# A change to a kernel

A Trainium2 kernel in raw Bass. Each change is traced through the code before it is run; then its result is given, and at the end why.

## The inputs

From the reference program:

~~~python
D_MODEL = 1024
BATCH = 1
SEQ = 256
DEPTH = 2
N_MEM = 256
D_FF = 2816
EPS = 1e-6
GLA_HEADS = 4
GLA_DK = D_MODEL // 2 // GLA_HEADS
GLA_DV = D_MODEL // GLA_HEADS
GLA_GATE_RANK = 16
GLA_GATE_TAU = 16.0
GLA_CHUNK = 64
MLA_HEADS = 8
MLA_Q_RANK = 384
MLA_KV_RANK = 256
MLA_NOPE = 128
MLA_ROPE = 64
MLA_DV = 128
ROPE_BASE = 10000.0
Q_BLOCK = 128
MEM_HEADS = 4
MEM_DH = 128
MEM_Q_WIDTH = MEM_HEADS * MEM_DH
MIX_WIDTH = D_MODEL + MEM_Q_WIDTH
GLA_WIDTHS = (GLA_HEADS * GLA_DK, GLA_HEADS * GLA_DK, GLA_HEADS * GLA_DV,
              GLA_GATE_RANK, GLA_HEADS * GLA_DV, MEM_Q_WIDTH)
GLA_IN = sum(GLA_WIDTHS)
GLA_SPLITS = tuple(int(c) for c in np.cumsum(GLA_WIDTHS)[:-1])
MLA_WIDTHS = (MLA_Q_RANK, MLA_KV_RANK, MLA_ROPE, MEM_Q_WIDTH)
MLA_IN = sum(MLA_WIDTHS)
MLA_SPLITS = tuple(int(c) for c in np.cumsum(MLA_WIDTHS)[:-1])
N_GLA = (DEPTH + 1) // 2
N_MLA = DEPTH // 2
HEAD_DIM = 64
N_TOK_HEADS = 12
N_KV_HEADS = 3
GQA_GROUP = N_TOK_HEADS // N_KV_HEADS
def setup_inputs(seed=0):
    out = dict(first_inputs(seed))
    for name, value in second_inputs(seed + 1).items():
        if name != "x":
            out[name + "_2"] = value
    return out
def setup_inputs(seed=0):
    import zlib
    import numpy as np
    out = dict(_drawn_inputs(seed))
    spreads = {}
    factors = {'ffn1_norm': 2.892,
     'ffn2_norm': 3.92,
     'mem_norm': 8.0,
     'memq_norm': 8.0,
     'memk_norm': 8.0,
     'gla_out_norm': 4.428,
     'mla_q_norm': 8.0,
     'mla_kv_norm': 7.179,
     'mla_qn_norm': 8.0,
     'mla_qr_norm': 8.0,
     'mla_kn_norm': 8.0,
     'mla_kr_norm': 8.0,
     'mem_norm_g_2': 6.487,
     'g_mix_post_2': 20.883,
     'attn_sink_2': 64.0,
     'qk_norm_g_2': 38.906,
     'g_ffn_pre_2': 10.334,
     'g_ffn_post_2': 22.27}
    for name, (base, spread) in spreads.items():
        noise = np.random.default_rng([zlib.crc32(name.encode()), seed]).standard_normal(out[name].shape)
        drawn = base * np.exp(spread * noise) if base else spread * noise
        out[name] = __import__('jax').numpy.asarray(drawn.astype(out[name].dtype))
    for name, factor in factors.items():
        out[name] = (out[name] * factor).astype(out[name].dtype)
    return out
~~~

## The kernel

This version passes the check below. Parts that the changes do not touch are left out, as marked.

~~~python
from contextlib import ExitStack
import numpy as np
import concourse.bass as bass
from concourse import mybir
ALU = mybir.AluOpType
ACT = mybir.ActivationFunctionType
F32 = mybir.dt.float32
F32R = mybir.dt.float32r
U32 = mybir.dt.uint32
AX_X = mybir.AxisListType.X
P = 128
S = 256
TT = S // P
D = 1024
KD = D // P
# ... lines 16 to 19 left out
NB = 4
RAW, RING, LEAD = 3, 6, 3
GH, GDK, GDV, GC, GTAU, GRANK = 4, 128, 256, 64, 16.0, 16
MH, NOPE, ROPE, MDV, QR, KVR = 8, 128, 64, 128, 384, 256
XH, XD = 4, 128
CW = QR + KVR + ROPE
QH, KH, HD = 12, 3, 64
# ... lines 27 to 32 stand in the diff
    return np.cos(ang), np.sin(ang)
# ... lines 34 to 41 left out
    cc, sc = rotation(pos % 64, HD // 2, 10000.0)
# ... lines 43 to 88 left out
    at, col, index = {}, 0, {"act": 0, "dve": 0}
# ... lines 90 to 94 left out
STAT, STAT_W = statistics()
# ... lines 96 to 116 left out
        self.w, self.units, self.turn = w, [], {}
    def rows(self, m, per=1):
        k, c = m.shape
        tiles = m.reshape(k // P, P, c)
# ... lines 121 to 125 left out
    def columns(self, m):
        u = np.zeros((P, KD, P), np.float32)
        u[:, :, :m.shape[1]] = m.reshape(KD, P, -1).transpose(1, 0, 2)
        self.units.append(u.reshape(P, UNIT))
    def norm(self, *_):
        pass
# ... lines 132 to 184 left out
def build(nc, units, x_in, mem_in, mem2_in, const_in, gain_in, row_in, alpha_in, post_in, out):
    NU = units.shape[0]
    with ExitStack() as ctx:
        def sb(name, shape, dt=F32):
            return ctx.enter_context(nc.sbuf_tensor(name, shape, dt))
        def sem(name):
            return ctx.enter_context(nc.semaphore(name))
        ps = ctx.enter_context(nc.psum_tensor("ps", [P, 8, 512], F32))
        ps_y = ps[:, 0:4, :].rearrange("p (t j) c -> p t (j c)", t=TT)
# ... lines 194 to 197 left out
        rows = sb("rows", [P, TT, D])
        junk = sb("junk", [P, D])
        act_hi = sb("act_hi", [P, 12, S], F32R)
        act_lo = sb("act_lo", [P, 12, S], F32R)
        sil = sb("sil", [P, 2, S])
        hid = sb("hid", [P, 2, S])
# ... lines 204 to 206 left out
        prob = sb("prob", [P, NB, TT, S])
        probT = sb("probT", [P, 2, TT, S])
        kmT = sb("kmT", [P, 4, S])
        vm = sb("vm", [P, TT, 512])
# ... lines 211 to 216 stand in the diff
        row = sb("row", [P, ROW_W])
        alpha = sb("alpha", [GRANK, 512])
        lowT = sb("lowT", [GRANK, S])
        decay = sb("decay", [P, 4 * GH])
        sums = sb("sums", [P, STAT_W])
# ... lines 222 to 227 stand in the diff
        es = sb("es", [P, NB, TT])
# ... lines 229 to 231 left out
        ident = c_("ident")
        def a_(at, n):
            return arena[:, at:at + n]
        def stat(name, t=rstd):
            _, _, _, col, cols, _ = STAT[name]
            return t[:, col:col + cols]
        raw_landed = [sem(f"raw_landed{n}") for n in range(RAW)]
        x_landed = sem("x_landed")
# ... lines 240 to 244 left out
        unit_used = sem("unit_used")
        ss_act = sem("ss_act")
        ss_dve = sem("ss_dve")
        mean_ready = sem("mean_ready")
        rstd_ready = sem("rstd_ready")
        half_ready = sem("half_ready")
        rows_ready = sem("rows_ready")
        turned = sem("turned")
        turn_hi = sem("turn_hi")
        turn_taken = sem("turn_taken")
# ... lines 255 to 260 stand in the diff
        hid_lo_ready = sem("hid_lo_ready")
# ... lines 262 to 275 left out
        junked = sem("junked")
        out_landed = sem("out_landed")
        block = ctx.enter_context(nc.Block())
        G_Q, G_K, G_A, G_B, G_C, G_QI, G_KJ, G_QX, G_KD, G_V = (1024 * n for n in range(10))
        G_KDT, G_S, G_STATE, G_R = 0, 1024, 2048, 5120
        M_QN, M_QR, M_KN, M_KR, M_C, M_Q = 0, 2048, 3072, 5120, 5376, 6784
        B_P, B_QT, B_KD, B_KT = 0, 2816, 4352, 5120
# ... lines 283 to 285 left out
        g_v, g_r = arena3(G_V, TT, 1024), arena3(G_R, TT, 1024)
# ... lines 287 to 289 left out
        m_c = arena3(M_C, TT, CW)
        m_q = arena3(M_Q, TT, MH * (NOPE + ROPE))
        m_kv = arena3(M_Q, TT, MH * (NOPE + MDV))
        m_qnT, m_qrT, m_knT, m_krT = (arena3(M_QN, MH, S), arena3(M_QR, MH // 2, S), arena3(M_KN, MH, S),
                                      a_(M_KR, S))
        b_p, b_qT, b_kT = arena3(B_P, TT, INW), arena3(B_QT, QH // 2, S), arena3(B_KT, KH, S)
# ... lines 296 to 335 left out
        def turn_tiles(src, n, width=P):
            return [[src[:, t, k * width:(k + 1) * width] for t in range(TT)] for k in range(n)]
        @block.sync
        def _(sp):
# ... lines 340 to 349 left out
            with sp.Fori(1, loops + 1) as i:
                for k in range(RING):
                    sp.wait_ge(lo_ready, i * RING + (k - RAW + 1))
                    sp.dma_start(raw[:, k % RAW, :],
                                 units[bass.ds(i * RING + k, 1)].rearrange("o p c -> p (o c)")
                                 ).then_inc(raw_landed[k % RAW], 16)
# ... lines 356 to 363 stand in the diff
            class Stages:
                posts = xs = 0
                def stats(self, *names):
                    for name in names:
                        n, index, who, col, cols, mean = STAT[name]
                        pool.wait_ge(ss_act if who == "act" else ss_dve, index)
                        nc.gpsimd.tensor_scalar(means[:, col:col + cols], sums[:, col:col + cols], 1.0 / mean, EPS,
                                                ALU.mult, ALU.add).then_inc(mean_ready, 1)
                        pool.wait_ge(mean_ready, n)
                        nc.gpsimd.tensor_tensor(rstd[:, col:col + cols], means[:, col:col + cols],
                                                minus_half[:, 0:cols], ALU.pow).then_inc(rstd_ready, 1)
                def load_memory(self, src):
                    pool.dma_start(mem_rows, src).then_inc(mem_landed, 16)
                def norm_beside_memory(self, name, _g, _k, m):
                    self.stats(name)
                def norm(self, name, *_):
# ... lines 380 to 385 stand in the diff
                def end(self, end):
                    if end.startswith(("post", "fpost")):
                        pool.wait_ge(x_ready, self.xs)
                        pool.dma_start(gpost[:], post_in[self.posts:self.posts + 1, :].partition_broadcast(P)
# ... lines 390 to 396 stand in the diff
                    self.stats("memk1", "cq", "ckv", "kr", "qn", "qr", "kn")
# ... lines 398 to 401 left out
                def out(self, _n, end):
                    self.end(end)
                def gqa(self, b):
# ... lines 405 to 413 stand in the diff
            act.dma_start(row[:], row_in.partition_broadcast(P)).then_inc(params_landed, 16)
            act.dma_start(alpha[:], alpha_in).then_inc(params_landed, 16)
# ... lines 416 to 423 stand in the diff
                    act.wait_ge(act_step, self.steps)
                def projected(self, n):
                    self.used += n
                    act.wait_ge(unit_used, self.used)
                def split(self, n):
                    for _ in range(n):
                        u = self.u
                        if u >= NU:
                            return
                        act.wait_ge(raw_landed[u % RAW], 16 * (u // RAW + 1))
                        if u >= RING:
                            act.wait_ge(unit_used, u - RING + 1)
                        nc.scalar.activation(whi[:, u % RING, :], raw[:, u % RAW, :], ACT.Copy).then_inc(hi_ready, 1)
                        self.u += 1
# ... lines 438 to 446 left out
                def squares(self, name, src):
                    for t, s_ in enumerate(src):
                        n, col = STAT[name][1], STAT[name][3]
                        self.square(s_, sums[:, col + t:col + t + 1], t == len(src) - 1)
                def square(self, src, total_, last):
                    if self.junked:
                        act.wait_ge(junked, self.junked)
                    ins = nc.scalar.activation(junk[:, 0:src.shape[-1]], src, ACT.Square, accum_out=total_)
                    ins.then_inc(junked, 1)
                    self.junked += 1
# ... lines 457 to 477 stand in the diff
                    self.squares(name, [x[:, t, :] for t in range(TT)])
                    self.split(4)
# ... lines 480 to 500 left out
                        self.take_hi(range(at, at + 4), 4)
                def ffn(self, name, g, k, end, m=None):
                    if self.u == 0:
                        act.wait_ge(params_landed, 80)
# ... lines 505 to 518 stand in the diff
                    def two_chunks(i, left=RING):
                        for cc in range(2):
                            for k3 in range(3):
                                if 3 * cc + k3 >= left:
                                    continue
                                u = u0 + 3 * cc + k3
                                act.wait_ge(raw_landed[u % RAW], i * (16 * RING // RAW) + 16 * (u // RAW + 1))
# ... lines 526 to 532 stand in the diff
                    for i in range(loops, (CH - 2) // 2):
                        two_chunks(i, NU - u0 - i * RING)
# ... lines 535 to 540 left out
                    self.end(end)
# ... lines 542 to 549 stand in the diff
                    self.end(end)
                def gla(self):
                    self.split(9)
                    self.projected(9)
                    nc.scalar.activation(a_(G_Q, 1024), ps[:, 0:2, :].rearrange("p a b -> p (a b)"), ACT.Copy,
                                         scale=GDK ** -0.5).then_inc(evac_act, 1)
# ... lines 556 to 563 left out
                    for dst, src, sc in ((G_QI, G_A, 1), (G_KJ, G_A, -1), (G_QX, G_B, 1), (G_KD, G_C, 1)):
                        nc.scalar.activation(a_(dst, 1024), a_(src, 1024), ACT.Exp,
                                             scale=sc / GTAU).then_inc(gla_act, 1)
                    self.projected(8)
# ... lines 568 to 575 stand in the diff
                    for t in range(TT):
# ... lines 577 to 581 left out
                    self.take_hi([at + k % 2 for k in range(KD)], 0)
# ... lines 583 to 613 stand in the diff
                    n, base = len(jobs), self.jobs
                    for s in range(n + 5):
                        if 1 <= s <= n:
                            j, job = s - 1, jobs[s - 1]
                            act.wait_ge(top_ready, base + j + 1)
# ... lines 619 to 642 left out
        def _(dve):
            V = nc.vector
            class Stages:
                u = used = g = th = ea = xs = gu = jobs = rr = steps = posts = 0
                def step(self, ins):
                    ins.then_inc(dve_step, 1)
                    self.steps += 1
                    dve.wait_ge(dve_step, self.steps)
# ... lines 651 to 653 left out
                def split(self, n):
                    for _ in range(n):
                        u = self.u
                        if u >= NU:
                            return
                        dve.wait_ge(hi_ready, u + 1)
                        V.tensor_tensor(wlo[:, u % RING, :], raw[:, u % RAW, :], whi[:, u % RING, :].bitcast(F32),
                                        ALU.subtract).then_inc(lo_ready, 1)
                        self.u += 1
# ... lines 663 to 674 left out
                def take(self, dsts):
                    for pair in pairs(dsts):
                        self.g += 1
                        dve.wait_ge(turned, self.g)
                        for n, (d, col) in enumerate(pair):
                            src = ps[:, 6 + (self.g - 1) % 2, n * S:(n + 1) * S]
                            if col is None:
                                ins = V.tensor_copy(d, src)
                            else:
                                ins = V.tensor_scalar(d, src, gain[:, col:col + 1], None, ALU.mult)
                        ins.then_inc(turn_taken, 1)
                def scaled(self, name, src):
                    n, _, _, col, _, _ = STAT[name]
                    dve.wait_ge(rstd_ready, n)
# ... lines 689 to 703 stand in the diff
                    n, _, _, col, cols, _ = STAT[name]
# ... lines 705 to 745 left out
                def ffn(self, name, g, k, end, m=None):
                    if self.u == 0:
                        dve.wait_ge(params_landed, 80)
                        dve.wait_ge(x_landed, 16)
                    self.norm(name, g, k)
                    if self.u == 0:
# ... lines 752 to 768 stand in the diff
                    u0 = self.u
                    def two_chunks(i, left=RING):
                        for cc in range(2):
                            for k3 in range(3):
                                u = u0 + 3 * cc + k3
                                if 3 * cc + k3 < left:
                                    dve.wait_ge(hi_ready, i * RING + (u + 1))
                                    V.tensor_tensor(wlo[:, u % RING, :], raw[:, u % RAW, :],
                                                    whi[:, u % RING, :].bitcast(F32),
# ... lines 778 to 783 stand in the diff
                        two_chunks(i)
# ... lines 785 to 794 left out
                def end(self, end):
                    dve.wait_ge(unit_used, self.used)
                    if self.xs == 0:
# ... lines 798 to 824 stand in the diff
                    self.end(end)
                def gla(self):
# ... lines 827 to 829 left out
                    V.tensor_copy(lowT[:], ps[0:GRANK, 4, 0:S]).then_inc(gla_dve, 1)
                    V.tensor_copy(a_(G_K, 1024), ps[:, 2:4, :].rearrange("p a b -> p (a b)")).then_inc(evac_dve, 1)
# ... lines 832 to 873 left out
                    for n in range(3):
                        dve.wait_ge(gla_pe, 3 + n)
                        for h in range(GH):
                            if n == 0:
                                ins = V.tensor_copy(g_state[:, h, 0, :], u4[:, h, :])
                            else:
                                ins = V.scalar_tensor_tensor(out=g_state[:, h, n, :], in0=g_state[:, h, n - 1, :],
                                                             scalar=decay[:, 4 * h + n:4 * h + n + 1],
# ... lines 882 to 889 stand in the diff
                    for t in range(TT):
# ... lines 891 to 904 left out
                def rotate(self, v, heads, half, cos, sin):
# ... lines 906 to 912 left out
                    self.step(V.tensor_tensor(d_, v[:, :, 1, :], cb, ALU.mult))
                    V.tensor_tensor(v[:, :, 0, :], a, b, ALU.subtract)
# ... lines 915 to 923 stand in the diff
                        for t in range(TT):
                            ins = V.tensor_scalar(rows[:, t, a:b], m_c[:, t, a:b], rstd[:, col + t:col + t + 1],
                                                  None, ALU.mult)
# ... lines 927 to 934 stand in the diff
                    self.square_sums("qn", qn, MH, NOPE, rows)
# ... lines 936 to 939 left out
                    n, _, _, col, _, _ = STAT["kr"]
# ... lines 941 to 955 left out
                    self.step(ins)
                    V.tensor_copy(m_c[:, 1, 0:512], rows[:, 1, 0:512]).then_inc(rows_ready, 1)
# ... lines 958 to 965 stand in the diff
                    self.scale_heads("kn", kn, kn, MH, NOPE).then_inc(rows_ready, 1)
# ... lines 967 to 976 stand in the diff
# ... lines 977 to 1002 left out
                def attention(self, jobs):
                    n, base = len(jobs), self.jobs
                    for s in range(n + 5):
# ... lines 1006 to 1017 left out
                                V.tensor_scalar(top[:, j % NB, :], inv[:, j % NB, :], -job["scale"], None,
                                                ALU.mult).then_inc(top_ready, 1)
                            else:
                                self.step(V.tensor_scalar(inv[:, j % NB, :], inv[:, j % NB, :], job["scale"], job["sink"],
                                                          ALU.mult, ALU.max))
# ... lines 1023 to 1035 left out
                        if s >= 5:
                            j, job = s - 5, jobs[s - 5]
                            a, m = job["rows"]
                            dve.wait_ge(head_hi, base + j + 1)
# ... lines 1040 to 1044 left out
        @block.tensor
# ... lines 1046 to 1052 stand in the diff
                    self.u += 1
                    return u % RING
                def banks_free(self):
                    if self.ea:
                        pe.wait_ge(evac_act, self.ea)
                    if self.ed:
                        pe.wait_ge(evac_dve, self.ed)
                    if self.xs:
                        pe.wait_ge(x_ready, self.xs)
                def turn(self, tiles):
                    for pair in pairs(tiles):
                        self.g += 1
                        if self.g > 2:
                            pe.wait_ge(turn_taken, self.g - 2)
                        for n, tile in enumerate(pair):
                            for t in range(TT):
                                at = n * S + t * P
                                ins = T.transpose(ps[:, 6 + (self.g - 1) % 2, at:at + P], tile[t], ident)
                        ins.then_inc(turned, 1)
                def ready_rows(self, n):
                    self.rr += n
# ... lines 1074 to 1082 stand in the diff
                    pieces = [(a, min(width, a + 512)) for a in range(0, width, 512)]
                    for k in range(n_kt):
                        if k in between:
                            between[k]()
                        if k % per == 0:
                            slot = self.unit()
                        w0 = (k % per) * width
                        first, last = k == 0, k == n_kt - 1
                        for t in range(TT):
                            tok = slice(t * P, (t + 1) * P)
                            hi, lo = act_hi[:, kt0 + k, tok], act_lo[:, kt0 + k, tok]
                            for a_part, w_part, s0, s1 in ((hi, whi, True, False), (hi, wlo, False, False),
                                                           (lo, whi, False, True)):
                                for j, (a, b) in enumerate(pieces):
                                    ins = T.matmul(ps[:, 2 * t + j, 0:b - a], a_part,
                                                   w_part[:, slot, w0 + a:w0 + b],
                                                   start=first and s0, stop=last and s1)
                        if k % per == per - 1 or last:
                            ins.then_inc(unit_used, 1)
# ... lines 1102 to 1127 left out
                def ffn(self, name, g, k_, end, m=None):
                    if self.u == 0:
# ... lines 1130 to 1147 stand in the diff
                        for t in range(TT):
                            tok = slice(t * P, (t + 1) * P)
                            for h_part, w_part, s0, s1 in ((hid_hi, whi, True, False), (hid_hi, wlo, False, False),
                                                           (hid_lo, whi, False, True)):
                                for j in range(2):
                                    ins = T.matmul(ps[:, 2 * t + j, :], h_part[:, c % 2, tok],
                                                   w_part[:, slot, j * 512:(j + 1) * 512],
# ... lines 1155 to 1162 stand in the diff
                    u += 5
# ... lines 1164 to 1170 stand in the diff
                    if m is not None:
                        self.turn_memory(m, 1)
# ... lines 1173 to 1187 stand in the diff
                    for m in range(2 * GH + 1):
                        slot = self.unit()
                        out_ = ps[:, m // 2, (m % 2) * S:(m % 2 + 1) * S]
# ... lines 1191 to 1257 left out
                def mla(self):
# ... lines 1259 to 1278 left out
                    self.ready_rows(1)
# ... lines 1280 to 1285 stand in the diff
                        self.memory_keys(2)
                    self.project(KD, INW - 1024, 2)
# ... lines 1288 to 1294 left out
                def attention(self, jobs):
# ... lines 1296 to 1298 left out
                    for s in range(n + 4):
# ... lines 1300 to 1318 left out
                        if s >= 4:
                            j, job = s - 4, jobs[s - 4]
                            pe.wait_ge(probT_ready, base + j + 1)
                            if j >= 2:
                                pe.wait_ge(head_lo, base + j - 1)
# ... lines 1324 to 1326 left out
                                               start=k == 0, stop=k == TT - 1)
# ... lines 1328 to 1334 stand in the diff
def kernel(**inputs):
# ... lines 1336 to 1345 left out
    rows = np.concatenate([w["mla_qr_norm"].ravel(), w["mla_kr_norm"].ravel(), w["qk_norm_g_2"].ravel(),
                           w["attn_sink_2"].ravel()])[None]
# ... lines 1348 to 1362 left out
~~~

## The check

Each version is built for the chip and then run in the instruction-level simulator with its race detector on. The run must end, and the outputs must be finite and agree with the reference within bounds. A version can fail by a data race, a semaphore race, a deadlock, NaN or inf, wrong values, a read of memory that it has not written, or a refusal by the build. The simulator fills memory that was never written with NaN and refuses most reads of bytes that still belong to an earlier tile.

## Change 1, to the kernel above

~~~diff
--- before.py
+++ after.py
@@ -27,6 +27,7 @@
 QW, KW, MW = QH * HD, KH * HD, 4 * HD
 INW = QW + 2 * KW + MW
 MASKED = -1e30
+HALF = [slice(0, 512), slice(512, D)]
 def rotation(pos, dims, theta):
     inv = (1.0 / theta ** (np.arange(0, dims, 2, dtype=np.float32) / np.float32(dims))).astype(np.float32)
     ang = pos.astype(np.float32)[:, None] * inv[None, :]
@@ -211,6 +212,9 @@
         qm = sb("qm", [P, TT, 512])
         km = qm
         qmT = sb("qmT", [P, 4, S])
+        diag = prob[:, 0].rearrange("p t s -> p (t s)")[:, 0:S]
+        inv_rms = prob[:, 1, 0, :]
+        scaled = prob[:, 2:4]
         gpost = sb("gpost", [P, D])
         const = sb("const", [P, CONST_W])
         gain = sb("gain", [P, GAIN_W])
@@ -222,6 +226,7 @@
         means = sb("means", [P, STAT_W])
         rstd = sb("rstd", [P, STAT_W])
         minus_half = sb("minus_half", [P, 32])
+        ones = sb("ones", [P, P])
         top = sb("top", [P, NB, TT])
         total = sb("total", [P, NB, TT])
         inv = sb("inv", [P, NB, TT])
@@ -255,6 +260,10 @@
         evac_act = sem("evac_act")
         evac_dve = sem("evac_dve")
         x_ready = sem("x_ready")
+        diag_ready = sem("diag_ready")
+        scaled_ready = sem("scaled_ready")
+        post_row = sem("post_row")
+        post_square = sem("post_square")
         sil_ready = sem("sil_ready")
         hid_ready = sem("hid_ready")
         hid_hi_ready = sem("hid_hi_ready")
@@ -356,8 +365,13 @@
             for u in range((loops + 1) * RING, NU):
                 sp.wait_ge(lo_ready, u - RAW + 1)
                 load(u, u % RAW)
+            for n in range(2):
+                sp.wait_ge(x_ready, XS - 1 + n)
+                sp.dma_start(out[:, :, HALF[n]], x[:, :, HALF[n]]).then_inc(out_landed, 16)
+            sp.wait_ge(out_landed, 32)
         @block.gpsimd
         def _(pool):
+            nc.gpsimd.memset(ones[:], 1.0)
             nc.gpsimd.memset(minus_half[:], -0.5).then_inc(half_ready, 1)
             pool.wait_ge(half_ready, 1)
             pool.dma_start(mem_rows, mem_in).then_inc(mem_landed, 16)
@@ -380,6 +394,11 @@
                     self.stats(name)
                 def ffn(self, name, _g, _k, end, m=None):
                     self.stats(name)
+                    pool.wait_ge(rstd_ready, STAT[name][0])
+                    r = stat(name)
+                    for t in range(TT):
+                        ins = nc.gpsimd.tensor_scalar(diag[:, t * P:(t + 1) * P], ident, r[:, t:t + 1], None, ALU.mult)
+                    ins.then_inc(diag_ready, 1)
                     if m is not None:
                         self.stats(f"mem{m}")
                     self.end(end)
@@ -390,7 +409,7 @@
                                        ).then_inc(post_landed, 16)
                         self.posts += 1
                         self.stats(end)
-                    self.xs += 1
+                    self.xs += 2
                 def gla(self):
                     self.stats("memk0", "gla")
                 def mla(self):
@@ -405,9 +424,6 @@
                     if b == 1:
                         self.stats("bqk")
             model(Stages())
-            pool.wait_ge(x_ready, XS)
-            pool.dma_start(out, x[:]).then_inc(out_landed, 16)
-            pool.wait_ge(out_landed, 16)
         @block.scalar
         def _(act):
             act.dma_start(const[:, P:], const_in[:, P:]).then_inc(params_landed, 16)
@@ -416,8 +432,7 @@
             class Stages:
                 u = used = 0
                 g = th = 0
-                pd = xs = gu = hd = rs = jobs = mems = steps = 0
-                junked = 0
+                xs = gu = jobs = steps = junked = posts = 0
                 def step(self, ins):
                     ins.then_inc(act_step, 1)
                     self.steps += 1
@@ -457,21 +472,19 @@
                     if last:
                         act.wait_ge(junked, self.junked)
                         nc.scalar.nop().then_inc(ss_act, 1)
-                def norm(self, name, g, k, src=None):
-                    if src is None:
-                        src = x
-                        if self.xs:
-                            act.wait_ge(x_ready, self.xs)
-                        else:
-                            act.wait_ge(x_landed, 16)
-                    self.squares(name, [src[:, t, :] for t in range(TT)])
+                def norm(self, name, g, k):
                     at = GAIN_AT[g] + k
                     self.take_hi(range(at, at + KD), 0)
-                def project(self, units_, dst, width):
+                    self.squares(name, [x[:, t, :] for t in range(TT)])
+                def project(self, units_, dst, name=None):
                     self.split(units_)
                     self.projected(units_)
+                    scale = 1.0
+                    if name is not None:
+                        act.wait_ge(rstd_ready, STAT[name][0])
+                        scale = stat(name)[:, 0:1]
                     for a, b, d in dst:
-                        ins = nc.scalar.activation(d[:, 0, :], ps_y[:, 0, a:b], ACT.Copy)
+                        ins = nc.scalar.activation(d[:, 0, :], ps_y[:, 0, a:b], ACT.Copy, scale=scale)
                     ins.then_inc(evac_act, 1)
                 def norm_beside_memory(self, name, g, k, m):
                     act.wait_ge(x_ready, self.xs)
@@ -505,14 +518,14 @@
                     self.norm(name, g, k)
                     if self.u == 0:
                         self.split(LEAD)
-                    def chunk(c, i, i2, base, used):
-                        act.wait_ge(unit_used, i * RING + used)
-                        nc.scalar.activation(sil[:, c % 2, :], ps[:, 4 + c % 2, 0:S], ACT.Silu).then_inc(sil_ready, 1)
+                    def chunk(c, i2, base):
+                        act.wait_ge(scaled_ready, base + 1 + i2)
+                        nc.scalar.activation(sil[:, c % 2, :], scaled[:, c % 2, 0, :], ACT.Silu).then_inc(sil_ready, 1)
                         act.wait_ge(hid_ready, base + 1 + i2)
                         nc.scalar.activation(hid_hi[:, c % 2, :], hid[:, c % 2, :], ACT.Copy).then_inc(hid_hi_ready, 1)
                     for c in range(2):
                         self.split(2 + c)
-                        chunk(c, 0, 0, self.gu + c, self.used + 2 + 2 * c)
+                        chunk(c, 0, self.gu + c)
                         if c == 1 and m is not None:
                             self.turn_memory(m, 0)
                     u0 = self.u
@@ -526,7 +539,7 @@
                                 act.wait_ge(unit_used, i * RING + (u - RING + 1))
                                 nc.scalar.activation(whi[:, u % RING, :], raw[:, u % RAW, :],
                                                      ACT.Copy).then_inc(hi_ready, 1)
-                            chunk(cc, i, i * 2, self.gu + 2 + cc, self.used + 5 + 3 * cc + 2)
+                            chunk(cc, i * 2, self.gu + 2 + cc)
                     loops = min((CH - 2) // 2, (NU - u0) // RING)
                     with act.Fori(0, loops) as i:
                         two_chunks(i)
@@ -542,8 +555,15 @@
                 def end(self, end):
                     if end.startswith(("post", "fpost")):
                         act.wait_ge(unit_used, self.used)
-                        self.squares(end, [ps_y[:, t, :] for t in range(TT)])
-                    self.xs += 1
+                        _, _, _, col, _, _ = STAT[end]
+                        for t in range(TT):
+                            act.wait_ge(*((junked, self.junked) if t == 0 else (post_row, self.posts + 1)))
+                            nc.scalar.activation(junk[:], ps_y[:, t, :], ACT.Square,
+                                                 accum_out=sums[:, col + t:col + t + 1]).then_inc(post_square, 1)
+                            act.wait_ge(post_square, 2 * self.posts + t + 1)
+                        nc.scalar.nop().then_inc(ss_act, 1)
+                        self.posts += 1
+                    self.xs += 2
                 def out(self, n, end):
                     self.split(n)
                     self.used += n
@@ -568,8 +588,8 @@
                     nc.scalar.activation(g_v[:, 0, :], ps_y[:, 0, :], ACT.Copy).then_inc(evac_act, 1)
                     self.memory_keys(0)
                     self.g += 2
-                    self.project(8, [(0, 1024, g_r)], 1024)
-                    self.project(4, [(0, 512, qm)], 512)
+                    self.project(8, [(0, 1024, g_r)])
+                    self.project(4, [(0, 512, qm)])
                     act.wait_ge(evac_dve, self.pd_dve())
                     nc.scalar.activation(a_(G_R, 2048), a_(G_R, 2048), ACT.Silu).then_inc(gla_act, 1)
                     act.wait_ge(gla_pe, 6)
@@ -583,31 +603,32 @@
                 def pd_dve(self):
                     return EVAC_DVE_GLA
                 def mla(self):
-                    self.project(8, [(0, CW, m_c)], CW)
+                    self.project(8, [(0, CW, m_c)])
                     self.memory_keys(1)
                     act.wait_ge(evac_dve, EVAC_DVE_C)
                     act.wait_ge(evac_act, EVAC_DVE_C)
                     self.squares("cq", [m_c[:, t, 0:QR] for t in range(TT)])
                     self.squares("ckv", [m_c[:, t, QR:QR + KVR] for t in range(TT)])
                     self.squares("kr", [m_c[:, t, QR + KVR:] for t in range(TT)])
-                    self.project(4, [(0, 512, qm)], 512)
+                    self.project(4, [(0, 512, qm)])
                     self.take_hi([GAIN_AT["mla_q_norm"] + k for k in range(3)]
                                  + [GAIN_AT["mla_kv_norm"] + k for k in range(2)], 0)
-                    self.project(3, [(0, 1024, m_q[:, :, 0:1024])], 1024)
-                    self.project(2, [(0, 512, m_q[:, :, 1024:1536])], 512)
+                    self.project(3, [(0, 1024, m_q[:, :, 0:1024])])
+                    self.project(2, [(0, 512, m_q[:, :, 1024:1536])])
                     self.g += 4 + 2 + 1
-                    self.project(2, [(0, 1024, m_kv[:, :, 0:1024])], 1024)
-                    self.project(2, [(0, 1024, m_kv[:, :, 1024:2048])], 1024)
+                    self.project(2, [(0, 1024, m_kv[:, :, 0:1024])])
+                    self.project(2, [(0, 1024, m_kv[:, :, 1024:2048])])
                     self.g += 4
                     self.attention(mla_jobs())
                 def memory_heads(self, i):
                     self.g += 2
                     self.attention(memory_jobs(i))
                 def gqa(self, b):
-                    self.project(8, [(0, 1024, b_p[:, :, 0:1024])], 1024)
+                    rms = "pre1" if b == 1 else None
+                    self.project(8, [(0, 1024, b_p[:, :, 0:1024])], rms)
                     if b == 0:
                         self.memory_keys(2)
-                    self.project(4, [(0, INW - 1024, b_p[:, :, 1024:INW])], INW - 1024)
+                    self.project(4, [(0, INW - 1024, b_p[:, :, 1024:INW])], rms)
                     self.g += 3 + 2 + 1
                     self.attention(gqa_jobs(b))
                 def attention(self, jobs):
@@ -689,15 +710,19 @@
                     for t in range(TT):
                         V.tensor_scalar(rows[:, t, 0:src.shape[-1]], src[:, t, :], rstd[:, col + t:col + t + 1], None,
                                         ALU.mult).then_inc(rows_ready, 1)
-                def norm(self, name, g, k, src=None):
-                    self.scaled(name, x if src is None else src)
+                def norm(self, name, g, k):
                     at = GAIN_AT[g] + k
                     self.take_lo(range(at, at + KD), 0)
-                def project(self, units_, dst, width):
+                def project(self, units_, dst, name=None):
                     self.split(units_)
                     self.projected(units_)
+                    if name is not None:
+                        dve.wait_ge(rstd_ready, STAT[name][0])
                     for a, b, d in dst:
-                        ins = V.tensor_copy(d[:, 1, :], ps_y[:, 1, a:b])
+                        if name is None:
+                            ins = V.tensor_copy(d[:, 1, :], ps_y[:, 1, a:b])
+                        else:
+                            ins = V.tensor_scalar(d[:, 1, :], ps_y[:, 1, a:b], stat(name)[:, 1:2], None, ALU.mult)
                     ins.then_inc(evac_dve, 1)
                     self.ea += 1
                 def square_sums(self, name, src, heads, width, tmp):
@@ -752,17 +777,26 @@
                         self.split(LEAD)
                     def hidden(c, i2, base):
                         dve.wait_ge(sil_ready, base + 1 + i2)
-                        V.tensor_tensor(hid[:, c % 2, :], sil[:, c % 2, :], ps[:, 4 + c % 2, S:2 * S],
+                        V.tensor_tensor(hid[:, c % 2, :], sil[:, c % 2, :], scaled[:, c % 2, 1, :],
                                         ALU.mult).then_inc(hid_ready, 1)
+                    def scale(c, i, i2, base, used):
+                        dve.wait_ge(unit_used, i * RING + used)
+                        V.tensor_tensor(scaled[:, c % 2], ps[:, 4 + c % 2, :].rearrange("p (e s) -> p e s", e=2),
+                                        inv_rms.unsqueeze(1).to_broadcast([P, 2, S]), ALU.mult
+                                        ).then_inc(scaled_ready, 1)
                     def low(c, i2, base):
                         dve.wait_ge(hid_hi_ready, base + 1 + i2)
                         V.tensor_tensor(hid_lo[:, c % 2, :], hid[:, c % 2, :], hid_hi[:, c % 2, :].bitcast(F32),
                                         ALU.subtract).then_inc(hid_lo_ready, 1)
                     self.split(2)
+                    self.take([(inv_rms, None)])
+                    scale(0, 0, 0, self.gu, self.used + 2)
+                    self.split(1)
                     hidden(0, 0, self.gu)
                     self.split(1)
                     low(0, 0, self.gu)
-                    self.split(2)
+                    scale(1, 0, 0, self.gu + 1, self.used + 4)
+                    self.split(1)
                     hidden(1, 0, self.gu + 1)
                     if m is not None:
                         self.turn_memory(m, 0)
@@ -778,6 +812,8 @@
                                                     ALU.subtract).then_inc(lo_ready, 1)
                                 if k3 == 0:
                                     low(cc + 1, i * 2, self.gu + 1 + cc)
+                                if k3 == 1:
+                                    scale(cc, i, i * 2, self.gu + 2 + cc, self.used + 7 + 3 * cc)
                             hidden(cc, i * 2, self.gu + 2 + cc)
                     loops = min((CH - 2) // 2, (NU - u0) // RING)
                     with dve.Fori(0, loops) as i:
@@ -798,27 +834,24 @@
                         dve.wait_ge(x_landed, 16)
                     if end.startswith(("post", "fpost")):
                         n, _, _, col, _, _ = STAT[end]
-                        dve.wait_ge(rstd_ready, n)
                         self.posts += 1
                         dve.wait_ge(post_landed, 16 * self.posts)
-                        for t in range(TT):
-                            ins = V.scalar_tensor_tensor(out=rows[:, t, :], in0=ps_y[:, t, :],
-                                                         scalar=rstd[:, col + t:col + t + 1], in1=gpost[:],
-                                                         op0=ALU.mult, op1=ALU.mult)
-                        ins.then_inc(evac_dve, 1)
-                        self.ea_dve_wait()
-                        ins = V.tensor_tensor(x[:], x[:], rows[:], ALU.add)
+                        V.tensor_tensor(rows[:, 1, :], ps_y[:, 1, :], gpost[:], ALU.mult).then_inc(post_row, 1)
+                        dve.wait_ge(post_square, 2 * self.posts - 1)
+                        self.step(V.tensor_tensor(rows[:, 0, :], ps_y[:, 0, :], gpost[:], ALU.mult))
+                        dve.wait_ge(rstd_ready, n)
+                        for h in HALF:
+                            for t in range(TT):
+                                ins = V.scalar_tensor_tensor(out=x[:, t, h], in0=rows[:, t, h],
+                                                             scalar=rstd[:, col + t:col + t + 1], in1=x[:, t, h],
+                                                             op0=ALU.mult, op1=ALU.add)
+                            ins.then_inc(x_ready, 1)
                     else:
-                        ins = V.scalar_tensor_tensor(out=x[:], in0=ps_y, scalar=0.5 if end == "half" else 1.0,
-                                                     in1=x[:], op0=ALU.mult, op1=ALU.add)
-                        ins.then_inc(x_ready, 1)
-                        self.xs += 1
-                        return
-                    ins.then_inc(x_ready, 1)
-                    self.xs += 1
-                evs = 0
-                def ea_dve_wait(self):
-                    self.step(V.nop() if False else V.memset(inv[:, 0, 0:1], 0.0))
+                        for h in HALF:
+                            V.scalar_tensor_tensor(out=x[:, :, h], in0=ps_y[:, :, h],
+                                                   scalar=0.5 if end == "half" else 1.0, in1=x[:, :, h],
+                                                   op0=ALU.mult, op1=ALU.add).then_inc(x_ready, 1)
+                    self.xs += 2
                 def out(self, n, end):
                     self.split(n)
                     self.used += n
@@ -882,8 +915,8 @@
                                                              in1=u4[:, h, :], op0=ALU.mult, op1=ALU.add)
                         ins.then_inc(gla_dve, 1)
                         dve.wait_ge(gla_dve, 9 + n)
-                    self.project(8, [(0, 1024, g_r)], 1024)
-                    self.project(4, [(0, 512, qm)], 512)
+                    self.project(8, [(0, 1024, g_r)])
+                    self.project(4, [(0, 512, qm)])
                     dve.wait_ge(gla_act, 6)
                     n, _, _, col, _, _ = STAT["gla"]
                     dve.wait_ge(rstd_ready, n)
@@ -915,9 +948,9 @@
                     self.step(V.tensor_tensor(v[:, :, 1, :], c_2, d_, ALU.add))
                 def mla(self):
                     self.norm_memory_keys(1)
-                    self.project(8, [(0, CW, m_c)], CW)
+                    self.project(8, [(0, CW, m_c)])
                     self.memory_keys(1)
-                    self.project(4, [(0, 512, qm)], 512)
+                    self.project(4, [(0, 512, qm)])
                     for name, a, b in (("cq", 0, QR), ("ckv", QR, QR + KVR)):
                         n, _, _, col, _, _ = STAT[name]
                         dve.wait_ge(rstd_ready, n)
@@ -927,8 +960,8 @@
                     ins.then_inc(rows_ready, 1)
                     self.take_lo([GAIN_AT["mla_q_norm"] + k for k in range(3)]
                                  + [GAIN_AT["mla_kv_norm"] + k for k in range(2)], 0)
-                    self.project(3, [(0, 1024, m_q[:, :, 0:1024])], 1024)
-                    self.project(2, [(0, 512, m_q[:, :, 1024:1536])], 512)
+                    self.project(3, [(0, 1024, m_q[:, :, 0:1024])])
+                    self.project(2, [(0, 512, m_q[:, :, 1024:1536])])
                     dve.wait_ge(evac_act, self.ea)
                     q4 = m_q.rearrange("p t (h w) -> p t h w", h=MH)
                     qn, qr = q4[:, :, :, 0:NOPE], q4[:, :, :, NOPE:]
@@ -958,8 +991,8 @@
                     self.take([(m_qnT[:, h, :], GAIN_AT["mla_qn_norm"]) for h in range(MH)])
                     self.take([(m_qrT[:, h, :], None) for h in range(MH // 2)])
                     self.take([(m_krT, None)])
-                    self.project(2, [(0, 1024, m_kv[:, :, 0:1024])], 1024)
-                    self.project(2, [(0, 1024, m_kv[:, :, 1024:2048])], 1024)
+                    self.project(2, [(0, 1024, m_kv[:, :, 0:1024])])
+                    self.project(2, [(0, 1024, m_kv[:, :, 1024:2048])])
                     dve.wait_ge(evac_act, self.ea)
                     kn = m_kv.rearrange("p t (h w) -> p t h w", h=MH)[:, :, :, 0:NOPE]
                     self.square_sums("kn", kn, MH, NOPE, rows)
@@ -967,10 +1000,11 @@
                     self.take([(m_knT[:, h, :], GAIN_AT["mla_kn_norm"]) for h in range(MH)])
                     self.attention(mla_jobs())
                 def gqa(self, b):
-                    self.project(8, [(0, 1024, b_p[:, :, 0:1024])], 1024)
+                    rms = "pre1" if b == 1 else None
+                    self.project(8, [(0, 1024, b_p[:, :, 0:1024])], rms)
                     if b == 0:
                         self.memory_keys(2)
-                    self.project(4, [(0, INW - 1024, b_p[:, :, 1024:INW])], INW - 1024)
+                    self.project(4, [(0, INW - 1024, b_p[:, :, 1024:INW])], rms)
                     dve.wait_ge(evac_act, self.ea)
                     H = QH + KH
                     qk = b_p[:, :, 0:H * HD].rearrange("p t (h w) -> p t h w", h=H)
@@ -1046,7 +1080,7 @@
         def _(pe):
             T = nc.tensor
             class Stages:
-                u = g = pd = ea = ed = xs = gu = jobs = rr = 0
+                u = g = ea = ed = xs = gu = jobs = rr = diags = 0
                 def unit(self):
                     u = self.u
                     pe.wait_ge(lo_ready, u + 1)
@@ -1074,9 +1108,19 @@
                     pe.wait_ge(rows_ready, self.rr)
                 def all_taken(self):
                     pe.wait_ge(turn_taken, self.g)
-                def norm(self, name, g, k, src=None):
-                    self.ready_rows(2)
-                    self.turn(turn_tiles(rows, KD))
+                def norm(self, name, g, k):
+                    def half(n):
+                        if self.xs:
+                            pe.wait_ge(x_ready, self.xs - 1 + n)
+                        else:
+                            pe.wait_ge(x_landed, 16)
+                    tiles = turn_tiles(x, KD)
+                    half(0)
+                    self.turn(tiles[0:4])
+                    half(1)
+                    self.turn(tiles[4:6])
+                def norm_last(self):
+                    self.turn(turn_tiles(x, KD)[6:8])
                 def project(self, n_kt, width, per=1, kt0=0, between={}):
                     self.banks_free()
                     self.all_taken()
@@ -1130,18 +1174,31 @@
                         pe.wait_ge(params_landed, 80)
                     self.norm(name, g, k_)
                     self.banks_free()
-                    self.all_taken()
-                    def columns(slot, out_, last_inc=None):
+                    def columns(slot, out_, first=False):
                         for k in range(KD):
+                            if first:
+                                if k == 2:
+                                    self.norm_last()
+                                if k % 2 == 0:
+                                    pe.wait_ge(turn_taken, turned0 + k // 2 + 1)
                             w = slice(k * P, (k + 1) * P)
                             T.matmul(out_, whi[:, slot, w], act_hi[:, k, :], start=k == 0, stop=False)
                             T.matmul(out_, whi[:, slot, w], act_lo[:, k, :], start=False, stop=False)
                             ins = T.matmul(out_, wlo[:, slot, w], act_hi[:, k, :], start=False, stop=k == KD - 1)
                         return ins
-                    def gate_up(c, slots, i, waits):
+                    turned0 = self.g - 3
+                    self.diags += 1
+                    def gate_up(c, slots, i, waits, first=False):
                         for n, slot in enumerate(slots):
                             pe.wait_ge(lo_ready, waits[n] + i * RING)
-                            columns(slot, ps[:, 4 + c % 2, n * S:(n + 1) * S]).then_inc(unit_used, 1)
+                            if first and n == 1 and c == 1:
+                                pe.wait_ge(diag_ready, self.diags)
+                                self.g += 1
+                                pe.wait_ge(turn_taken, self.g - 2)
+                                T.matmul(ps[:, 6 + (self.g - 1) % 2, 0:S], ones[:], diag, start=True, stop=True
+                                         ).then_inc(turned, 1)
+                            columns(slot, ps[:, 4 + c % 2, n * S:(n + 1) * S], first and c == 0 and n == 0
+                                    ).then_inc(unit_used, 1)
                     def down(c, slot, i, wait, base, first=False, last=False):
                         pe.wait_ge(hid_lo_ready, base + i * 2)
                         pe.wait_ge(lo_ready, wait + i * RING)
@@ -1155,8 +1212,8 @@
                                                    start=first and s0, stop=last and s1)
                         ins.then_inc(unit_used, 1)
                     u, gu = self.u, self.gu
-                    gate_up(0, [u % RING, (u + 1) % RING], 0, [u + 1, u + 2])
-                    gate_up(1, [(u + 2) % RING, (u + 3) % RING], 0, [u + 3, u + 4])
+                    gate_up(0, [u % RING, (u + 1) % RING], 0, [u + 1, u + 2], first=True)
+                    gate_up(1, [(u + 2) % RING, (u + 3) % RING], 0, [u + 3, u + 4], first=True)
                     down(0, (u + 4) % RING, 0, u + 5, gu + 1, first=True)
                     if m is not None:
                         self.turn_memory(m, 0)
@@ -1164,7 +1221,7 @@
                     with pe.Fori(0, (CH - 2) // 2) as i:
                         for cc in range(2):
                             v = u + 3 * cc
-                            pe.wait_ge(hid_ready, gu + cc + 1 + i * 2)
+                            pe.wait_ge(scaled_ready, gu + cc + 1 + i * 2)
                             gate_up(cc, [v % RING, (v + 1) % RING], i, [v + 1, v + 2])
                             down(cc + 1, (v + 2) % RING, i, v + 3, gu + 2 + cc)
                     u += 3 * (CH - 2)
@@ -1173,15 +1230,11 @@
                     down(CH - 1, u % RING, 0, u + 1, gu + CH, last=True)
                     self.u = u + 1
                     self.gu += CH
-                    self.xs += 1
-                    if end != "half":
-                        self.ed += 1
+                    self.xs += 2
                 def out(self, n, end):
                     pe.wait_ge(head_lo, self.jobs)
                     self.project(n, 1024)
-                    self.xs += 1
-                    if end != "add":
-                        self.ed += 1
+                    self.xs += 2
                 def gla(self):
                     self.banks_free()
                     self.all_taken()
@@ -1280,6 +1333,8 @@
                     self.turn([[m_kv[:, t, h * 256:h * 256 + NOPE] for t in range(TT)] for h in range(MH)])
                     self.attention(mla_jobs())
                 def gqa(self, b):
+                    if b == 1:
+                        self.norm_last()
                     self.project(KD, 1024)
                     self.evacs(1, 1)
                     if b == 0:
@@ -1328,7 +1383,7 @@
                             ins.then_inc(head_done, 1)
                     self.jobs += n
             model(Stages())
-XS = 10
+XS = 20
 EVAC_DVE_GLA = 5
 EVAC_DVE_C = 7
 EVAC_ACT_GLA = 2
~~~

### Trace

1. Hunks in order.
- Constants: `HALF` is two 512-column slices.
- Buffers: `diag`, `inv_rms` and `scaled` are views of `prob` slots 0, 1 and 2:4. `ones` is a new [128,128] fp32 tensor.
- Semaphores: `diag_ready`, `scaled_ready`, `post_row`, `post_square`.
- SP: takes the store over in two halves, on `x_ready` XS-1 and XS.
- Pool: memset of `ones`, `diag` built in `ffn`, `xs += 2`, old store removed.
- ACT: `norm` loses its x waits and does `take_hi` before `squares`. `project` gets an optional scale. `chunk` reads `scaled` instead of PSUM. `end` squares post rows whole.
- DVE: `norm` no longer forms scaled rows. `take([(inv_rms, None)])` and `scale` are new. `hidden` reads `scaled`. `end` works in halves.
- PE: `norm` transposes six tiles of x, `norm_last` the other two. `columns(first=True)` calls `norm_last` at k == 2. There is a ones-by-diag matmul, and `scaled_ready` replaces `hid_ready` in the loop. `gqa(1)` calls `norm_last`.
- `XS` goes from 10 to 20.

2. Arithmetic of the deferred norm. `diag[p, t*128+q] = ident[p,q] * r[p,t]`, and `ones.T @ diag` gives r[q,t] on every partition. Gate and up columns in banks 4 and 5 are [feature, token], so multiplying by `inv_rms` broadcast over e=2 scales each token. [P,2,S] against [P,2,S] agrees in shape. For `gqa(1)` the rows are tokens, and `stat(name)[:, 0:1]` on ACT with `[:, 1:2]` on DVE match t=0 and t=1. Values are sound.

3. Does Pool read `ident` before it lands? Pool waits `rstd_ready`, which follows `ss_act`, which follows ACT's `act.wait_ge(params_landed, 80)` in the first ffn. The DMA that fills const[:, 0:P] is in left-out lines, but if it counts on that semaphore the chain covers it. `ones` is written earlier on Pool, and for `ones` and `diag` PE waits through `diag_ready`. Pool cannot touch PSUM, and all its new operands are SBUF.

4. Do the views of `prob` collide with attention? `diag` is written after the rstd of an ffn, hence after squares of that ffn's x; where a previous `out` stage completed that x, that stage needed all head results. The last readers of `scaled` and `inv_rms` precede that ffn's `x_ready`, which later stages need. No open access is visible.

5. Counts at the end stage. For post row 1, DVE writes rows[:,1] and increments `post_row` to posts+1; ACT's t=1 square waits for it. DVE then waits `post_square` at 2*posts-1 (posts already raised), first stage 1, before touching ps_y[:,0]. So banks 0-1 and 2-3 are never shared in time: ACT on t=0 with DVE on t=1, then swapped. Each pair uses different banks. DVE waits `rstd_ready` after both rows. Two `x_ready` increments per stage double 10 to 20, and SP waits 19 and 20. Consistent.

6. Who releases the last transpose pair in the first ffn? PE starts with u=0, g=0, xs=0. `norm` waits `x_landed`, then `self.turn(tiles[0:4])` gives pairs 1 and 2, and `self.turn(tiles[4:6])` gives pair 3 after `turn_taken` reaches 1. `turned` is now 3, `turned0 = 0`. Pair 4 is produced only by `norm_last`.

7. Where is `norm_last` reached? `gate_up(0, [0, 1], 0, [1, 2], first=True)` executes `pe.wait_ge(lo_ready, waits[n] + i * RING)`, that is `lo_ready >= 1`, before entering `columns`. Only in there, at k == 2, does `self.norm_last()` run. PE therefore needs unit 0 split before it makes pair 4.

8. Who raises `lo_ready` to 1? DVE's `split`, after `dve.wait_ge(hi_ready, u + 1)`; `hi_ready` comes from ACT's `split`. In ACT's `ffn` the order is `act.wait_ge(params_landed, 80)`, `self.norm(name, g, k)`, then `if self.u == 0: self.split(LEAD)`. No split precedes `norm`: the class starts with `u = used = 0`, and the guard itself says u is still 0 after `norm`.

9. Does ACT's `norm` need pair 4? It calls `self.take_hi(range(at, at + KD), 0)` with KD = 8, so four pairs. The body of `take_hi` is left out, but its fourth pair reads PSUM that only `norm_last` fills. Banks 6 and 7 alternate, so pair 4 sits in bank 7 on top of pair 2; a read without a wait on `turned >= 4` would be a race in the earlier code too. The shown `take` on DVE waits `turned` at each pair. Could `take_hi` do the split inside? Then the guard after it would be dead code.

10. DVE is no help. Its `ffn` runs `self.norm`, whose `take_lo` also covers eight tiles, and only then `if self.u == 0: self.split(LEAD)`. Even if DVE reached its split, it would wait `hi_ready >= 1` from the blocked ACT.

11. The state reached: PE at `lo_ready >= 1` with 0; ACT at `turned >= 4` with 3; DVE behind ACT's fourth hi part. The Trainium skill's overview says each engine has its own instruction stream and they synchronize only through semaphores, so nothing jumps the order: ACT's activations and DVE's subtract are FIFO behind those waits. SP only loads raw units, and Pool waits for `ss_act`, which now comes after `take_hi`. The earlier code was free of this because PE's `norm` turned all four pairs before any weight wait.

12. Later ffns: with the splits running LEAD = 3 units ahead, unit u+1 can already be ready, so the same order works there. In `gqa(1)`, `norm_last` stands before `project` and any weight wait, so no cycle appears. The first ffn is the only place with u == 0.

13. Remaining places. The diag matmul for c=1, n=1 takes pair 5 of the turns, waits `turn_taken` 3, and DVE takes it after `split(2)`; ACT's own g count across this extra turn is in unprinted code. In the loop PE waits `scaled_ready` at gu+cc+1, the chunk that used the same bank, before overwriting it; that protects banks 4 and 5. No second fault is established.

14. Ranking: the cycle of steps 6 to 11 is certain on every schedule and comes within the first stage, before any output or data comparison. The residual doubt is the hidden body of `take_hi` and the hidden stage list, though the `self.u == 0` guards place an ffn first. The forecast is a deadlock.

Verdict before the run: it deadlocks (chance of passing: 8 in 100).

### Result

The version deadlocked.

~~~text
DeadlockException: Deadlock detected!
simulate(): machine quiescent with 35 timeline(s) still parked — deadlock:
  core 0 I-135: parked on SemWait { wait: SyncWait { sync_type: semaphore, id: 110, ant_name: Some("ss_act"), wait_mode: sem_ge_imm, wait_value: Some(1), wait_reg: None }, receive_overhead_ns: 35 }
  core 0 I-1998: parked on SemWait { wait: SyncWait { sync_type: semaphore, id: 117, ant_name: Some("turn_hi"), wait_mode: sem_ge_imm, wait_value: Some(4), wait_reg: None }, receive_overhead_ns: 7 }
[cut]
~~~

## Trying a fix

Steps 7 to 11: DVE's `turn_hi` at 4 lacks pair 4; Pool's `ss_act` at 1 follows it; the rest is cut. `split(LEAD)` must precede `norm`. Behind it, DVE's third split precedes `hidden(0)` but ACT's follows `chunk(0)`; ACT's `g` likely misses the diagonal turn.

~~~diff
--- before.py
+++ after.py
@@ -516,7 +516,7 @@
                     if self.u == 0:
                         act.wait_ge(params_landed, 80)
+                        self.split(LEAD)
                     self.norm(name, g, k)
-                    if self.u == 0:
-                        self.split(LEAD)
+                    self.g += 1
                     def chunk(c, i2, base):
                         act.wait_ge(scaled_ready, base + 1 + i2)
@@ -525,5 +525,5 @@
                         nc.scalar.activation(hid_hi[:, c % 2, :], hid[:, c % 2, :], ACT.Copy).then_inc(hid_hi_ready, 1)
                     for c in range(2):
-                        self.split(2 + c)
+                        self.split(3 - c)
                         chunk(c, 0, self.gu + c)
                         if c == 1 and m is not None:
@@ -773,7 +773,6 @@
                         dve.wait_ge(params_landed, 80)
                         dve.wait_ge(x_landed, 16)
+                        self.split(LEAD)
                     self.norm(name, g, k)
-                    if self.u == 0:
-                        self.split(LEAD)
                     def hidden(c, i2, base):
                         dve.wait_ge(sil_ready, base + 1 + i2)
~~~

Three units become ready without the norm, so PE reaches `norm_last`. ACT splits three units before `chunk(0)`, giving DVE `hi_ready` 6 before `hidden(0)`; the total stays five. One more in ACT's `g` matches DVE's `take` and PE's turn. The risks are the unprinted body of `take_hi`, where `g` likely picks the bank, and an ordering or value fault that the deadlock hid. Chance of passing: 77 in 100.

The patched version failed with a data race.

~~~text
RaceCondition: Single-core race (core 0)
READ(prob) without proper synchronization with prior op WRITE(prob) which is DVE instruction #14, but this READ is only synchronized with DVE instructions through #12.
Prior Instruction I-2011 : DVE TensorCopy wait:S[turned]>=5 out=[dt.float32@prob_set+512:[[2048, 128], [1, 256]]] in=[dt.float32@ps_set+3072:[[4096, 128], [1, 256]]]  update:S[turn_taken]++1
Current Instruction I-2013 : DVE TensorTensor wait:S[unit_used]>=2 out=[dt.float32@prob_set+1024:[[2048, 128], [1, 512]]] in=[dt.float32@ps_set+2048:[[4096, 128], [1, 512]], dt.float32@prob_set+512:[[2048, 128], [0, 2], [1, 256]]] op=AluOpType.mult  update:S[scaled_ready]++1
~~~

### A second try, on top of the first

The run shows the deadlock gone, its cause and patch borne out as far as the run went, and a race that it hid. I-2011, the `tensor_copy` of `self.take([(inv_rms, None)])`, writes `prob` at 512 and raises `turn_taken`. I-2013, `scale(0, ...)`, reads the same bytes but waits only for `unit_used` at 2, which PE raises for both columns of chunk 0 and which says nothing of that copy. DVE is known complete through #12; the copy is #14. The change introduced both lines with nothing between them. The Trainium skill's Vector engine page says that queue order alone does not make such a read safe. A wait is needed for the copy's own increment: `take` has raised DVE's `self.g` to that pair's count. Later `scale` calls follow it too.

~~~diff
--- before.py
+++ after.py
@@ -790,4 +790,5 @@
                     self.split(2)
                     self.take([(inv_rms, None)])
+                    dve.wait_ge(turn_taken, self.g)
                     scale(0, 0, 0, self.gu, self.used + 2)
                     self.split(1)
~~~

`turn_taken` rises once per pair, and PE already compares it with the same turn count, so the wait ends when the copy does and adds no dependence on another engine. The other new DVE reads are covered: `hidden` through `sil_ready`, and the post rows through `self.step` and `rstd_ready`. The remaining risk is a fault further on, in the half stores, the post stage or ACT's turn count, which the run had not reached. Chance of passing: 77 in 100.

The patched version passed the check.

The first run shows the deadlock gone; the second, a pass, shows the race gone too. The patch cures both and keeps the change's design, giving up no printed part of it. No run tested `self.split(3 - c)` or `self.g += 1` alone; the first follows from printed waits, the second rests on a guess that the left-out `take_hi` counts turns by `self.g`. The patched version was not run on a chip.

## Why change 1 failed

The rule for the deadlock comes from the code: the producer of a wait must not be queued behind a consumer of what that wait releases. Before the change PE's `norm` turned all eight tiles before any wait for a weight unit, so ACT and DVE could finish their norm before `self.split(LEAD)`. The cycle lies in the engines' own instruction order and semaphore waits, so a chip would hang too.

The race has another rule: an engine other than PE that reads what an earlier instruction of its own wrote needs a wait or an explicit drain that covers that write. PE's `unit_used` follows the gate and up matmuls, not DVE's copy of `inv_rms`. The old `hidden` read PSUM and `sil` only, so no such read stood there. The Trainium skill's VectorE page measured stale reads of this kind on trn2, so a chip could scale some tokens wrongly.

The trace in hindsight. Steps 6 to 11 decided the first result. The body of `take_hi` was left out; the parked `turn_hi` agrees with a demand for a fourth pair.

The arithmetic of step 2 holds, but it says nothing of order, and no step checks the order on DVE between `take` and `scale(0, ...)`. Step 13's "No second fault is established" missed that race, which the first try's run showed.

The same sentence of step 13 also missed a second cycle. After LEAD = 3, DVE's `split(2)` and `split(1)` need `hi_ready` 6 before `hidden(0)`, while ACT's `self.split(2 + c)` gives 5 before `chunk` waits for `hid_ready` (no run showed it alone). `self.split(3 - c)` in the patched version removes it. The ACT turn count that step 13 left open was likely short by one; `self.g += 1` supplies it.

To carry over. When part of a producer's work is moved behind a new semaphore wait, as `norm_last` was moved behind `lo_ready`, check in every stage, the first above all, and on every engine, that the increments for that wait are issued before any wait for the moved work. Then count the splits issued before each later cross-engine wait, and see that each new read, on an engine other than PE, of what the same engine wrote earlier has a wait or an explicit drain that covers that write.
